# A change to a kernel

A Trainium2 kernel in raw Bass. Each change is traced through the code before it is run; then its result is given, and at the end why.

## The inputs

From the reference program:

~~~python
D_MODEL = 1024
BATCH = 1
SEQ = 1024
DEPTH = 1
DEC_BATCH = 1
DEC_SEQ = 32
PAST_LEN = 2048
CHUNK = 64
N_META = 16
D_LRU = 512
LRU_BLOCKS = 8
LRU_BLOCK = D_LRU // LRU_BLOCKS
CONV_W = 4
LRU_C = 8.0
MLSTM_HEADS = 4
MLSTM_HEAD_DIM = 128
D_MLSTM = MLSTM_HEADS * MLSTM_HEAD_DIM
D_MIX = D_LRU + D_MLSTM
D_IN = 2 * D_LRU + 4 * D_MLSTM + 2 * MLSTM_HEADS
PEER_HEADS = 8
PEER_KEYS = 128
PEER_EXPERTS = PEER_KEYS * PEER_KEYS
PEER_QDIM = 256
PEER_HALF = PEER_QDIM // 2
PEER_TOPK = 16
PEER_BLOCK = 128
EPS = 1e-6
kernel_name = 'hymba_rglru_mlstm_peer_stream_step'
~~~

The reference program's inputs, by name, type and shape:

~~~text
x_prompt: float32 [1, 1024, 1024]
x_sample: float32 [1, 32, 1024]
state_conv: float32 [1, 1, 3, 512]
state_lru: float32 [1, 1, 512]
state_mlstm_c: float32 [1, 1, 4, 128, 128]
state_mlstm_n: float32 [1, 1, 4, 128]
state_mlstm_m: float32 [1, 1, 4]
meta_tokens: float32 [16, 1024]
w_in: float32 [1, 1024, 3080]
b_gates: float32 [1, 8]
conv_w: float32 [1, 4, 512]
conv_b: float32 [1, 512]
lru_wa: float32 [1, 8, 64, 64]
lru_ba: float32 [1, 512]
lru_wx: float32 [1, 8, 64, 64]
lru_bx: float32 [1, 512]
lru_lambda: float32 [1, 512]
mlstm_norm: float32 [1, 512]
w_out: float32 [1, 1024, 1024]
norm_mix: float32 [1, 1024]
norm_ffn: float32 [1, 1024]
peer_wq: float32 [1, 1024, 2048]
peer_keys1: float32 [1, 128, 128]
peer_keys2: float32 [1, 128, 128]
peer_u: float32 [1, 16384, 1024]
peer_v: float32 [1, 16384, 1024]
norm_final: float32 [1024]
~~~

## The kernel

This version passes the check below. Parts that the changes do not touch are left out, as marked.

~~~python
import numpy as np
import concourse.bass as bass
from concourse import mybir
from contextlib import ExitStack
D_MODEL = 1024
SEQ = 1024
SAMPLE = 32
META = 16
D_LRU = 512
HEADS = 4
HEAD = 128
CONV_W = 4
D_IN = 2 * D_LRU + 4 * HEADS * HEAD + 2 * HEADS
PEER_HEADS = 8
TOPK = 16
P = 128
CM = D_MODEL // P
FT = D_LRU // P
BLOCKS = SEQ // P
EPS = 1e-6
GELU_CUBIC = 0.044715
# ... lines 22 to 28 stand in the diff
VECS = 5 * FT + CM
MASKED = -1.0e30
HEAD_TICKS = TOPK
BLOCK_TICKS = PEER_HEADS * HEAD_TICKS
COPY_LAG = 2
QUERY_TICKS = 7
# ... lines 35 to 40 stand in the diff
T_XL, T_GATES, T_GL, T_Q, T_K, T_V, T_O = 37, 43, 45, 52, 59, 66, 73
T_CONV = 44
T_ROWS = 46
T_GELU = 51
T_LRU = 55
T_CHUNK = 74
# ... lines 47 to 52 stand in the diff
MIXER_LEAD = 3
def spread(ap, axis, n):
    shape = list(ap.shape)
    shape[axis] = n
    return ap.to_broadcast(shape)
def is_count(v, number):
    return isinstance(v, int) and v == number
def program(nc, x_prompt, x_sample, meta, w_in, vecs, conv_w, b_gates, lru_wa, lru_wx, w_out, ffn_row, final_row,
            wq, keys, peer_u, peer_v, conv0, lru0, c0, m0, y_prompt, y_sample, conv_out, lru_out, c_out, m_out):
    fp32, u32 = mybir.dt.float32, mybir.dt.uint32
    ALU, ACT, AX = mybir.AluOpType, mybir.ActivationFunctionType, mybir.AxisListType
    ctx = ExitStack()
    with ctx:
        def sb(name, shape, dt=fp32):
            return ctx.enter_context(nc.sbuf_tensor(name, shape, dt))
        def sem(name):
            return ctx.enter_context(nc.semaphore(name))
        win = sb("win", [P, CM, D_IN])
        wout = sb("wout", [P, CM, D_MODEL])
# ... lines 72 to 79 stand in the diff
        ident = sb("ident", [P, P])
        mask = sb("mask", [P, P])
        rep = sb("rep", [P, SAMPLE])
        iota = sb("iota", [P, TOPK])
        ones4 = sb("ones4", [HEADS, 1])
        eps = sb("eps", [P, 1])
        neg = sb("neg", [P, 2 * FT])
        nbf = sb("nbf", [HEADS, 1])
        decay_c = sb("decay_c", [P, 2 * FT])
        sp_t = sb("sp_t", [P, 6, FT])
        ring = sb("ring", [P, RING, D_MODEL])
        idx = sb("idx", [P, PEER_HEADS * TOPK], u32)
        gate = sb("gate", [P, PEER_HEADS * TOPK])
        dots = sb("dots", [P, PEER_HEADS * TOPK])
        coef = dots
        gl_a = sb("gl_a", [P, TOPK])
        gl_b = sb("gl_b", [P, TOPK])
        wv = sb("wv", [P, SETS, SAMPLE])
# ... lines 98 to 104 stand in the diff
        xl = sb("xl", [P, FT, CONV_W - 1 + P])
        G = sb("G", [P, FT, P])
        xc = sb("xc", [P, FT, P])
        qk = sb("qk", [P, 2 * FT, P])
        t34 = sb("t34", [P, 2 * FT, P])
        vt = sb("vt", [P, HEADS, HEAD + 1])
        kw = sb("kw", [P, HEADS, HEAD])
        C = sb("C", [P, HEADS, HEAD + 1])
        hst = sb("hst", [P, FT])
        mst = sb("mst", [HEADS, 1])
        dg4 = sb("dg4", [HEADS, HEADS])
        cols = sb("cols", [P, 5, HEADS])
        den = sb("den", [P, HEADS])
        stat = sb("stat", [P, 9])
        hstat = sb("hstat", [P, HEADS])
        tops = sb("tops", [P, 2, TOPK])
        topi = sb("topi", [P, 2, TOPK], u32)
        ci = sb("ci", [P, 3, TOPK], u32)
        eh = sb("eh", [P, 2, TOPK])
        gmax = sb("gmax", [P, PEER_HEADS])
        gsum = sb("gsum", [P, PEER_HEADS])
        qT, kT = qk[:, 0:FT, :], qk[:, FT:2 * FT, :]
        sigo = qk[:, 0:FT, :]
        t3, t4 = t34[:, 0:FT, :], t34[:, FT:2 * FT, :]
        t1 = xn[:, 0:512].rearrange("p (f t) -> p f t", f=FT)
        t2 = xn[:, 512:1024].rearrange("p (f t) -> p f t", f=FT)
# ... lines 131 to 137 stand in the diff
        choice = kflat
        temps_s, rows_s = ring[:, QUERY_SLOTS + 1, :], ring[:, QUERY_SLOTS + 2, :]
        xT_s = temps_s[:, 0:CM * SAMPLE].rearrange("p (c t) -> p c t", c=CM)
        qrow_s = temps_s[:, 256:512]
        q2_s = temps_s[:, 512:768].rearrange("p (f t) -> p f t", f=2)
        choice_s = ring[:, QUERY_SLOTS, 0:512]
        rowbuf = {"xl": rows_s[:, 0:512], "k": rows_s[:, 512:1024], "gates": temps_s[:, 768:768 + 2 * HEADS],
                  "gl": ring[:, QUERY_SLOTS, 0:512], "q": ring[:, QUERY_SLOTS, 512:1024]}
        BOTH = SAMPLE + META
        def wq_s(ft):
            return ring[:, ft % QUERY_SLOTS, :].rearrange("p (c t) -> p c t", c=CM)
        acc = ctx.enter_context(nc.psum_tensor("acc", [P, D_MODEL], fp32))
        xcur = ctx.enter_context(nc.psum_tensor("xcur", [P, D_MODEL], fp32))
        bank = [ctx.enter_context(nc.psum_tensor(f"bank{b}", [P, 512], fp32)) for b in range(4)]
        bA, bB, bC, bD = bank
        def by4(b):
            return b[:, :].rearrange("p (f t) -> p f t", f=FT)
        def pair(b):
            return b[:, 0:2 * (HEAD + 1)].rearrange("p (h e) -> p h e", h=2)
        s_small = sem("s_small")
        s_rows_bc = sem("s_rows_bc")
        s_state_in = sem("s_state_in")
        s_win = [sem(f"s_win{g}") for g in range(7)]
# ... lines 161 to 166 stand in the diff
        s_y_out = sem("s_y_out")
        s_state_out = sem("s_state_out")
        s_blocks = sem("s_blocks")
        s_const = sem("s_const")
        s_pool = sem("s_pool")
        s_setup = sem("s_setup")
        s_setup_e, s_setup_l, s_setup_a = sem("s_setup_e"), sem("s_setup_l"), sem("s_setup_a")
        s_reset = sem("s_reset")
        s_xcur = sem("s_xcur")
        s_dot, s_arg, s_gexp, s_coef = sem("s_dot"), sem("s_arg"), sem("s_gexp"), sem("s_coef")
        s_wv, s_vsum, s_acc0 = sem("s_wv"), sem("s_vsum"), sem("s_acc0")
        s_idx_ps, s_idxv, s_coef_ps, s_coefv, s_takes = sem("s_idx_ps"), sem("s_idxv"), sem("s_coef_ps"), sem("s_coefv"), sem("s_takes")
        s_acc_out, s_rstd_y, s_y = sem("s_acc_out"), sem("s_rstd_y"), sem("s_y")
        s_xn, s_xt_ps, s_xt = sem("s_xn"), sem("s_xt_ps"), sem("s_xt")
        s_xl_ps, s_xl, s_xc = sem("s_xl_ps"), sem("s_xl"), sem("s_xc")
        s_gl_ps, s_gl, s_gl_arg, s_gl_exp = sem("s_gl_ps"), sem("s_gl"), sem("s_gl_arg"), sem("s_gl_exp")
        s_ri_ps, s_ri_exp, s_ri1, s_i, s_r, s_a, s_m2, s_mult, s_lru = (sem(f"s_{n}") for n in ("ri_ps", "ri_exp", "ri1", "i", "r", "a", "m2", "mult", "lru"))
        s_q_ps, s_q, s_k_ps, s_k, s_v_ps, s_v = (sem(f"s_{n}") for n in ("q_ps", "q", "k_ps", "k", "v_ps", "v"))
        s_g_ps, s_fneg, s_fabs, s_fln, s_mrow, s_rows = (sem(f"s_{n}") for n in ("g_ps", "fneg", "fabs", "fln", "mrow", "rows"))
        s_dg, s_cols_ps, s_cols, s_bc_ps, s_qd, s_wmask, s_w = (sem(f"s_{n}") for n in ("dg", "cols_ps", "cols", "bc_ps", "qd", "wmask", "w"))
        s_kt_ps, s_kw, s_s_ps, s_p, s_num_ps, s_num, s_c_ps, s_c = (sem(f"s_{n}") for n in ("kt_ps", "kw", "s_ps", "p", "num_ps", "num", "c_ps", "c"))
        s_o_ps, s_o, s_o1, s_so, s_hsq, s_hrs, s_ym, s_ym_ps, s_ymT = (sem(f"s_{n}") for n in ("o_ps", "o", "o1", "so", "hsq", "hrs", "ym", "ym_ps", "ymT"))
        s_out_ps, s_h2, s_rstd2, s_xn2, s_x2_ps, s_x2 = (sem(f"s_{n}") for n in ("out_ps", "h2", "rstd2", "xn2", "x2_ps", "x2"))
        s_qp_ps, s_q2, s_score, s_topk, s_gmax, s_gate, s_sel = (sem(f"s_{n}") for n in ("qp_ps", "q2", "score", "topk", "gmax", "gate", "sel"))
        s_qs_tile, s_qrow, s_qs_ps, s_q2s, s_score_s = (sem(f"s_{n}") for n in ("qs_tile", "qrow", "qs_ps", "q2s", "score_s"))
        s_rows_ps, s_rowbuf = sem("s_rows_ps"), sem("s_rowbuf")
        s_ffn_ps = sem("s_ffn_ps")
        s_pool_turn, s_dve_turn, s_sp_turn = sem("s_pool_turn"), sem("s_dve_turn"), sem("s_sp_turn")
        s_dve, s_act = sem("s_dve"), sem("s_act")
        def streams_before(b):
            return 0 if b is None else b + 1
# ... lines 198 to 242 left out
        def spread_of(b):
            return b[:, 0:GROUPS * TOPK].rearrange("p (g j) -> p g j", g=GROUPS)
# ... lines 245 to 258 left out
        def _(sp):
            w_cols = w_in.rearrange("(c p) n -> p c n", p=P)
            def load_win(g):
                lo, hi = 512 * g, min(512 * g + 512, D_IN)
                sp.dma_start(win[:, :, lo:hi], w_cols[:, :, lo:hi]).then_inc(s_win[g], 16)
            def held():
                sp.sem_inc(s_sp_turn, 1)
            def load_wq(b, tiles):
                for ft in tiles:
                    if ft < 2:
                        sp.wait_ge(s_ym_ps, streams_before(b) + 1)
                    else:
                        sp.wait_ge(s_qp_ps, b * 16 + ft - 1)
                    held()
                    sp.dma_start(wq_buf[ft % 2][:, :, :], wq[ft]).then_inc(s_wq[ft % 2], 16)
            def store_states(stream, v, w):
                sp.wait_ge(s_lru, v + 1)
                sp.dma_start(conv_out[stream], xl[:, :, 0:CONV_W - 1]).then_inc(s_state_out, 16)
                sp.dma_start(lru_out[stream], hst[:, :]).then_inc(s_state_out, 16)
                sp.wait_ge(s_c, v + 1)
                sp.dma_start(c_out[stream], C[:, :, :]).then_inc(s_state_out, 16)
                sp.dma_start(m_out[stream], mst[:, :]).then_inc(s_state_out, 16)
            def store_y(b, dst):
                sp.wait_ge(s_y, streams_before(b) + 1)
                held()
                sp.dma_start(dst, xn[0:n_experts(b), :]).then_inc(s_y_out, 16)
            def load_x(b, block):
                sp.wait_ge(s_xcur, streams_before(b))
                held()
                sp.wait_ge(s_y_out, 16 * b)
                held()
                sp.dma_start(xn[:, :], block).then_inc(s_x, 16)
            sp.dma_start(xn[0:SAMPLE, :], x_sample).then_inc(s_x, 16)
            sp.dma_start(xn[SAMPLE:BOTH, :], meta).then_inc(s_x, 16)
            sp.dma_start(vec[:, :], vecs).then_inc(s_small, 16)
            sp.dma_start(cw[:, :, :], conv_w).then_inc(s_small, 16)
            sp.dma_start(bg[:, :], b_gates).then_inc(s_small, 16)
            sp.dma_start(keysT[:, :, :], keys).then_inc(s_small, 16)
            load_win(0)
            sp.dma_start(xl[:, :, 0:CONV_W - 1], conv0).then_inc(s_state_in, 16)
            sp.dma_start(hst[:, :], lru0).then_inc(s_state_in, 16)
            sp.dma_start(C[:, :, :], c0).then_inc(s_state_in, 16)
            sp.dma_start(mst[:, :], m0).then_inc(s_state_in, 16)
            for half in range(2):
                lo = half * 64
                sp.dma_start(wa[lo:lo + 64, :, :], lru_wa[half]).then_inc(s_blocks, 16)
# ... lines 305 to 330 stand in the diff
            sp.wait_ge(s_y_out, 16 * (BLOCKS + 1))
        @block.gpsimd
        def _(pool):
            pool.memset(ident[:, :], 0.0).then_inc(s_pool, 1)
            pool.memset(mask[:, :], 0.0).then_inc(s_pool, 1)
            pool.memset(rep[:, :], 0.0).then_inc(s_pool, 1)
            pool.memset(ones4[:, :], 1.0).then_inc(s_const, 1)
# ... lines 338 to 341 left out
            pool.wait_ge(s_pool, 3)
            pool.affine_select(out=ident[:, :], in_=ident[:, :], compare_op=ALU.not_equal, fill=1.0, base=0,
# ... lines 344 to 346 left out
            for q in range(COPIES):
                pool.affine_select(out=rep[:, :], in_=rep[:, :], compare_op=ALU.not_equal, fill=1.0,
                                   base=-SAMPLE * q, pattern=[[-1, SAMPLE]], channel_multiplier=1).then_inc(s_pool, 1)
                pool.wait_ge(s_pool, 4 + q)
            U, V = 0, 1
            def gathers(order, held):
# ... lines 353 to 355 left out
                for which, b, e in order:
# ... lines 357 to 365 left out
                    if b is None and which == U and e == QUERY_SLOTS:
                        pool.wait_ge(s_sel, SAMPLE // TOPK)
# ... lines 368 to 388 left out
        def _(pe):
            def mm(out, lhsT, rhs, start=True, stop=True):
                return nc.tensor.matmul(out, lhsT, rhs, start=start, stop=stop)
# ... lines 392 to 399 left out
            def project_part(v, n, b, lo, part, name):
# ... lines 401 to 404 left out
                if part == FT - 1:
                    pe.wait_ge(s_rowbuf, rows_count(name))
                    mine = tokens_of(v, n)
# ... lines 408 to 410 left out
            def mixer(v, w, n, full, tick, b=None):
                if tick == T_XT:
# ... lines 413 to 417 left out
                    if looped(v):
                        pe.wait_ge(s_q2, (w - 1) * 16)
# ... lines 420 to 444 left out
                if tick == T_GATES + 1:
                    if n == P:
                        last = project(bB[0:HEADS, P:P + n], D_IN - HEADS, HEADS, n)
                    else:
                        pe.wait_ge(s_rowbuf, rows_count("gates"))
                        mine = tokens_of(v, n)
# ... lines 451 to 508 left out
                if tick == T_V + 1:
# ... lines 510 to 517 left out
                    mm(bD[:, 16:20], spread(ones4[:, :], 1, P), dg4[:, :]).then_inc(s_cols_ps, 1)
# ... lines 519 to 568 left out
                if tick - T_OUT in OUT_PARTS:
# ... lines 570 to 576 left out
                    for half in range(2):
                        last = mm(bank[half][0:n, :], y, wout[:, c, 512 * half:512 * half + 512], start=c == 0, stop=c == CM - 1)
                    if c == CM - 1:
                        last.then_inc(s_out_ps, 1)
                if tick == T_NORM2 - 1:
                    if is_count(v, 0):
                        pe.wait_ge(s_rows_bc, 32)
                    pe.wait_ge(s_ymT, w + 1)
                    pe.wait_ge(s_c, v + 1)
# ... lines 586 to 592 stand in the diff
                    for c in range(CM):
                        last = nc.tensor.transpose(by4(bank[2 + c // 4])[:, c % 4, 0:n], xn[0:n, c * P:(c + 1) * P], ident[0:n, 0:n])
                    last.then_inc(s_x2_ps, 1)
            def query(b, head, step):
                half, part = divmod(step, 2)
                if not 0 <= step < 4:
                    return
                ft = 2 * head + half
# ... lines 601 to 613 stand in the diff
                    last.then_inc(s_qp_ps, 1)
                else:
                    if half == 0 and head >= 1:
                        pe.wait_ge(s_topk, heads_before(b) + head)
                    pe.wait_ge(s_q2, b * 16 + ft + 1)
                    mm(bA[:, P * half:P * half + P], q2[:, half, :], keysT[:, half, :]).then_inc(s_score, 1)
            def query_sample(tick):
                ft = tick - T_SAMPLE_Q
                if 0 <= ft < 2 * PEER_HEADS:
                    if ft == 0:
                        pe.wait_ge(s_x2, 1)
                    pe.wait_ge(s_wq_s[ft % QUERY_SLOTS], ft // QUERY_SLOTS * 16 + 16)
                    group, at = divmod(ft, 2 * COPIES)
                    q, half = divmod(at, 2)
                    out = acc[SAMPLE * q:SAMPLE * q + SAMPLE, 512 * group + P * half:512 * group + P * half + P]
                    for c in range(CM):
                        last = mm(out, xT_s[:, c, :], wq_s(ft)[:, c, :], start=c == 0, stop=c == CM - 1)
                    last.then_inc(s_qs_tile, 1)
                for group in range(2):
                    if tick == T_SAMPLE_Q + 8 * group + 9:
                        pe.wait_ge(s_qrow, group + 1)
                        for half in range(2):
                            last = nc.tensor.transpose(acc[:, 512 * group + 256 + P * half:512 * group + 256 + P * half + P],
                                                       qrow_s[:, P * half:P * half + P], ident[:, :])
                        last.then_inc(s_qs_ps, 1)
                    if tick == T_SAMPLE_Q + 8 * group + 11:
                        pe.wait_ge(s_q2s, group + 1)
# ... lines 641 to 646 stand in the diff
                pe.wait_ge(s_topk, 2)
                for half in range(2):
                    last = mm(acc[0:n, 512 * half:512 * half + 512], ident[0:n, 0:n], h[0:n, 512 * half:512 * half + 512], stop=False)
                last.then_inc(s_acc0, 1)
            def add_residual(b, tick):
                g = tick - T_RESIDUAL
                if not 0 <= g < GROUPS:
                    return
                if g == 0:
                    pe.wait_ge(s_h2, streams_before(b) + 1)
                for half in range(2):
                    lo = SAMPLE * ((g + GROUPS // 2 * half) % GROUPS)
                    last = mm(acc[lo:lo + SAMPLE, 512 * half:512 * half + 512], ident[:, SAMPLE * g:SAMPLE * g + SAMPLE],
                              h[:, 512 * half:512 * half + 512], start=False, stop=False)
                if g == GROUPS - 1:
# ... lines 662 to 668 stand in the diff
                    pe.wait_ge(s_takes, 1)
                pe.wait_ge(s_sel, heads_before(b) + head + 1)
                at = spread_tick(head)
                if at >= 2:
                    copied = b * PEER_HEADS + (at - 2) // TOPK
                else:
                    copied = (b - 1) * PEER_HEADS + (min(at, 0) + BLOCK_TICKS - 2) // TOPK
# ... lines 676 to 678 left out
            def spread_coef(b, g, tick, more):
                pe.wait_ge(s_coef, heads_before(b) + g + 1)
                if spread_bank(tick) is bB:
                    at = TOPK * g + TOPK + 1
                    seen = sum(1 for head in range(PEER_HEADS) if spread_tick(head) <= at)
                    if b < BLOCKS - 1:
                        seen += sum(1 for head in range(PEER_HEADS) if spread_tick(head) + BLOCK_TICKS <= at)
# ... lines 686 to 696 left out
            def expert_sum(b, j):
# ... lines 698 to 701 left out
                final = j == n - 1 if b is None else j >= n - GROUPS
                opens = b is not None and j < GROUPS
                if b is not None and j == 0:
                    pe.wait_ge(s_acc_out, streams_before(b))
                for half in range(2):
                    lo = 0 if b is None else SAMPLE * ((j + GROUPS // 2 * half) % GROUPS)
# ... lines 708 to 723 left out
            for tick in range(T_MIXER, BLOCK_TICKS):
                mixer(0, 0, SAMPLE, True, tick)
            for tick in range(T_MIXER, BLOCK_TICKS):
# ... lines 727 to 729 left out
            for step in range(LAG + MIXER_LEAD):
                if MIXER_LEAD <= step < SAMPLE - LAG + MIXER_LEAD:
                    expert_sum(None, step - MIXER_LEAD)
                for t in range(T_MIXER + MIXER_PACE * step, T_MIXER + MIXER_PACE * (step + 1)):
                    mixer(2, 1, P, True, t)
                    for head in range(PEER_HEADS):
                        if t < BLOCK_TICKS:
                            query(0, head, t - query_start(head))
                        if t < BLOCK_TICKS and t - BLOCK_TICKS == spread_tick(head):
                            spread_choice(0, head)
            for tick in range(LAG):
                expert_sum(None, SAMPLE - LAG + tick)
# ... lines 742 to 747 stand in the diff
                for tick in range(LAG):
                    expert_sum(b, P - LAG + tick)
                    if tick == 1:
                        spread_coef(b, PEER_HEADS - 1, tick, False)
# ... lines 752 to 760 stand in the diff
                    spread_coef(b, PEER_HEADS - 1, tick, False)
        @block.scalar
        def _(act):
            count = [0]
            def link(ins):
                count[0] += 1
                ins.then_inc(s_act, 1)
                act.wait_ge(s_act, count[0])
# ... lines 769 to 771 left out
            def a(out, in_, func, **kw):
                return nc.scalar.activation(out, in_, func, **kw)
            def rstd(n, col, width):
                link(a(stat[0:n, col + 1:col + 2], stat[0:n, col:col + 1], ACT.Ln, scale=1.0 / width, bias=eps[0:n, :]))
                return a(stat[0:n, col + 2:col + 3], stat[0:n, col + 1:col + 2], ACT.Exp, scale=-0.5)
# ... lines 777 to 779 left out
            def rows_out(b, width, name):
                act.wait_ge(s_rows_ps, rows_count(name))
                a(rowbuf[name][0:BOTH, :], b[0:BOTH, 0:width], ACT.Copy).then_inc(s_rowbuf, 1)
            def mixer(v, w, n, full, tick):
# ... lines 784 to 795 left out
                if full and tick == T_NORM:
                    act.wait_ge(s_x, 32 if is_count(v, 0) else 16 * v + 16)
# ... lines 798 to 803 left out
                    a(xn[0:m, :], xn[0:m, :], ACT.Copy, scale=stat[0:m, 2:3]).then_inc(s_xn, 1)
# ... lines 805 to 810 left out
                if tick == T_XL + 5:
# ... lines 812 to 816 left out
                    a(xl[:, :, CONV_W - 1:CONV_W - 1 + n], by4(bA)[:, :, 0:n], ACT.Copy).then_inc(s_xl, 1)
                if tick == T_ROWS - 1:
# ... lines 819 to 822 left out
                    a(rows[0][:, 0:n], bB[0:HEADS, P:P + n], ACT.Identity, scale=-1.0, bias=nbf[:, :]).then_inc(s_fneg, 1)
# ... lines 824 to 827 left out
                if full and tick == T_GELU:
                    act.wait_ge(s_gl_ps, w + 1)
                    a(G[:, :, 0:n], by4(bC)[:, :, 0:n], ACT.Copy)
                    a(t3[:, :, 0:n], by4(bC)[:, :, 0:n], ACT.Square).then_inc(s_gl, 1)
# ... lines 832 to 835 left out
                if tick == T_ROWS + 3:
# ... lines 837 to 839 left out
                    a(rows[4][:, 0:n], rows[4][:, 0:n], ACT.Exp, scale=-1.0, bias=mst[:, :]).then_inc(s_rows, 1)
                if full and tick == T_Q + 6:
                    act.wait_ge(s_q_ps, w + 1)
                    a(qT[:, :, 0:n], by4(bD)[:, :, 0:n], ACT.Copy).then_inc(s_q, 1)
                if tick == T_K + 7:
                    act.wait_ge(s_k_ps, v + 1)
                    a(kT[:, :, 0:n], by4(bC)[:, :, 0:n], ACT.Copy, scale=float(HEAD) ** -0.5).then_inc(s_k, 1)
# ... lines 847 to 862 left out
                if full and tick == T_V + 6:
                    act.wait_ge(s_v_ps, projected(v))
                    a(vt[0:m, :, 0:HEAD], by4(bB)[0:m, :, :], ACT.Copy).then_inc(s_v, 1)
# ... lines 866 to 869 left out
                if tick == T_V + 5:
                    act.wait_ge(s_cols_ps, v + 1)
                    a(cols[tokens_of(v, n), 0:3, :], bD[tokens_of(v, n), 0:12].rearrange("p (a h) -> p a h", a=3), ACT.Copy)
                    a(cols[:, 4, :], bD[:, 16:20], ACT.Copy).then_inc(s_cols, 1)
# ... lines 874 to 879 left out
                if full and tick == T_CHUNK + 6:
# ... lines 881 to 883 left out
                    a(sigo[0:n, :, :], by4(bD)[0:n, :, :], ACT.Exp, scale=-1.0).then_inc(s_o, 1)
# ... lines 885 to 896 left out
                if full and tick == T_NORM2 + 1:
                    act.wait_ge(s_h2, w + 1)
                    link(a(xn[0:n, :], h[0:n, :], ACT.Square, accum_out=stat[0:n, 3:4]))
                    rstd(n, 3, D_MODEL).then_inc(s_rstd2, 1)
                if full and tick == T_NORM2 + 4:
# ... lines 902 to 904 left out
                    a(to[:, 4:8, 0:n], by4(bD)[:, :, 0:n], ACT.Copy).then_inc(s_x2, 1)
# ... lines 906 to 909 left out
            def query(b, head, step):
                half = (step - 1) // 2
                if step in (1, 3):
                    ft = 2 * head + half
                    act.wait_ge(s_qp_ps, b * 16 + ft + 1)
                    if ft >= 2:
                        act.wait_ge(s_score, b * 16 + ft - 1)
                    a(q2[:, half, :], bank[2 + half][:, 0:P], ACT.Copy).then_inc(s_q2, 1)
                if step == 8:
                    weigh(head, heads_before(b) + head + 1)
            def query_sample(tick):
                for group in range(2):
                    if tick == T_SAMPLE_Q + 8 * group + 8:
                        act.wait_ge(s_qs_tile, 8 * group + 8)
                        a(qrow_s, acc[:, 512 * group:512 * group + 256], ACT.Copy).then_inc(s_qrow, 1)
                    if tick == T_SAMPLE_Q + 8 * group + 10:
                        act.wait_ge(s_qs_ps, group + 1)
                        a(q2_s[:, :, :], acc[:, 512 * group + 256:512 * group + 512].rearrange("p (f t) -> p f t", f=2),
                          ACT.Copy).then_inc(s_q2s, 1)
                    if tick == T_SAMPLE_Q + 8 * group + 15:
                        weigh(PEER_HEADS - 2 + group, group + 1)
            def take_over(b):
                act.wait_ge(s_xn2, streams_before(b) + 1)
                act.wait_ge(s_x2, streams_before(b) + 1)
# ... lines 934 to 948 left out
            def spread_coef(b, g, tick):
                act.wait_ge(s_coef_ps, b * PEER_HEADS + g + 1)
                act.wait_ge(s_wv, experts_before(b))
                for q in range(COPIES):
                    mine = slice(SAMPLE * q, SAMPLE * q + SAMPLE)
# ... lines 954 to 956 left out
            def weights(b, j):
# ... lines 958 to 965 left out
                if b is not None or j >= SETS:
                    act.wait_ge(s_vsum, experts_before(b) + j - SETS + 1)
                a(wv[:, j % SETS, :], rep[:, :], ACT.Copy, scale=at).then_inc(s_wv, 1)
# ... lines 969 to 979 left out
            def square_sums(b):
# ... lines 981 to 983 left out
                act.wait_ge(s_acc_out, streams_before(b) + 1)
# ... lines 985 to 987 left out
                rstd(n, 6, D_MODEL).then_inc(s_rstd_y, 1)
# ... lines 989 to 994 left out
            def beside(b, tick, more):
                for head in range(PEER_HEADS):
                    query(b, head, tick + BLOCK_TICKS - query_start(head))
# ... lines 998 to 1006 left out
            a(sp_t[:, 1, :], sp_t[:, 1, :], ACT.Exp, scale=-1.0).then_inc(s_setup_e, 1)
            act.wait_ge(s_setup_e, 1)
            a(sp_t[:, 2, :], sp_t[:, 1, :], ACT.Ln, bias=1.0).then_inc(s_setup_l, 1)
# ... lines 1010 to 1019 stand in the diff
            for step in range(LAG + MIXER_LEAD):
                if step == MIXER_LEAD:
                    gelu_exp(None, 0)
                if MIXER_LEAD <= step < SAMPLE - LAG + MIXER_LEAD:
                    weights(None, step - MIXER_LEAD)
                for t in range(T_MIXER + MIXER_PACE * step, T_MIXER + MIXER_PACE * (step + 1)):
                    mixer(2, 1, P, True, t)
                    for head in range(PEER_HEADS):
                        if t < BLOCK_TICKS:
# ... lines 1029 to 1031 left out
            for tick in range(LAG):
                weights(None, SAMPLE - LAG + tick)
# ... lines 1034 to 1057 left out
            b = BLOCKS - 1
            for tick in range(LAG, BLOCK_TICKS):
# ... lines 1060 to 1063 left out
                beside(b, tick, False)
            for tick in range(LAG):
                if tick == 0:
                    gelu_exp(b, PEER_HEADS - 1)
                weights(b, P - LAG + tick)
                if tick == 1:
                    spread_coef(b, PEER_HEADS - 1, tick)
            take_sums(b)
            square_sums(b)
        @block.vector
        def _(dve):
            count = [0]
            def link(ins):
                count[0] += 1
                ins.then_inc(s_dve, 1)
                dve.wait_ge(s_dve, count[0])
                return ins
# ... lines 1081 to 1085 left out
            tt, ts, stt = dve.tensor_tensor, dve.tensor_scalar, dve.scalar_tensor_tensor
            def setup():
                dve.wait_ge(s_small, 64)
                link(ts(sp_t[:, 0, :], vec[:, lam], -1.0, None, ALU.mult))
                stt(sp_t[:, 1, :], sp_t[:, 0, :], -1.0, sp_t[:, 0, :], ALU.mult, ALU.max).then_inc(s_setup_a, 1)
                ts(neg[:, :], vec[:, 0:2 * FT], -1.0, None, ALU.mult)
# ... lines 1092 to 1106 left out
                link(stt(ln, sp_t[:, 0, :], 0.0, ln, ALU.max, ALU.add))
                ts(decay_c[:, 0:FT], ln, -8.0, None, ALU.mult)
                ts(decay_c[:, FT:2 * FT], ln, 16.0, None, ALU.mult).then_inc(s_setup, 1)
            def top16(values, work, out_v, out_i):
                link(dve.max(out_v[:, 0:8], values))
                link(dve.match_replace(work, out_v[:, 0:8], values, -3.0e38))
                link(dve.max(out_v[:, 8:16], work))
                dve.max_index(out_i[:, 0:8], out_v[:, 0:8], values)
                return link(dve.max_index(out_i[:, 8:16], out_v[:, 8:16], work))
            def choose(scores, temp, hh, chosen, step):
                less, sums = temp[:, 0:TOPK * TOPK], temp[:, TOPK * TOPK:2 * TOPK * TOPK]
                square = [P, 2, TOPK, TOPK]
                hits = temp.rearrange("p (w k j) -> p w k j", w=2, k=TOPK)
                mine = slice(TOPK * hh, TOPK * hh + TOPK)
                if step == 0:
                    top16(scores[0], less[:, 0:P], tops[:, 0, :], topi[:, 0, :])
                if step == 1:
                    top16(scores[1], less[:, P:2 * P], tops[:, 1, :], topi[:, 1, :])
                    tt(sums.rearrange("p (a b) -> p a b", a=TOPK), spread(tops[:, 0, :].unsqueeze(2), 2, TOPK),
                       spread(tops[:, 1, :].unsqueeze(1), 1, TOPK), ALU.add).then_inc(s_topk, 1)
                best, among = gate[:, mine], ci[:, 0, :]
                if step == 2:
                    dve.wait_ge(s_topk, chosen)
                    held()
                    link(dve.max(best[:, 0:8], sums))
                    link(dve.match_replace(less, best[:, 0:8], sums, -3.0e38))
                    link(dve.max(best[:, 8:16], less))
                if step == 3:
                    dve.max_index(among[:, 0:8], best[:, 0:8], sums)
                    link(dve.max_index(among[:, 8:16], best[:, 8:16], less))
                    ts(gmax[:, hh:hh + 1], best[:, 0:1], -1.0, None, ALU.mult).then_inc(s_gmax, 1)
                    ts(ci[:, 1, :], among, 4, None, ALU.logical_shift_right)
                    link(ts(ci[:, 2, :], among, TOPK - 1, None, ALU.bitwise_and))
                if step == 4:
                    link(tt(hits, ci[:, 1:3, :].unsqueeze(3).to_broadcast(square),
                            iota[:, :].unsqueeze(1).unsqueeze(1).to_broadcast(square), ALU.is_equal))
                    link(tt(hits, hits, topi[:, :, :].unsqueeze(2).to_broadcast(square), ALU.mult))
                if step == 5:
                    link(dve.tensor_reduce(eh[:, :, :], hits, AX.X, ALU.add))
                    link(stt(ef[:, :], eh[:, 0, :], float(P), eh[:, 1, :], ALU.mult, ALU.add))
                    dve.tensor_copy(idx[:, mine], ef[:, :]).then_inc(s_sel, 1)
            def query(b, head, step):
# ... lines 1149 to 1154 left out
                if step == 5:
                    if head >= PEER_HEADS - SAMPLE // TOPK:
                        dve.wait_ge(s_vsum, SAMPLE)
                pair_of = [bA[:, P * half:P * half + P] for half in range(2)]
                choose(pair_of, choice, head, heads_before(b) + head + 1, step)
            def spread_choice(b, head):
                dve.wait_ge(s_idx_ps, b * PEER_HEADS + head + 1)
                for q in range(COPIES):
                    mine = slice(SAMPLE * q, SAMPLE * q + SAMPLE)
# ... lines 1164 to 1174 left out
            def mixer(v, w, n, full, tick):
# ... lines 1176 to 1193 left out
                if tick == T_ROWS:
                    dve.wait_ge(s_fneg, v + 1)
                    stt(rows[1][:, 0:n], rows[0][:, 0:n], -1.0, rows[0][:, 0:n], ALU.mult, ALU.max).then_inc(s_fabs, 1)
                if tick == T_ROWS + 2:
# ... lines 1198 to 1203 left out
                    tt(rows[0][:, 0:n], rows[2][:, 0:n], rows[4][:, 0:n], ALU.add).then_inc(s_mrow, 1)
                if full and tick == T_GELU + 1:
# ... lines 1206 to 1208 left out
                    ts(t3[:, :, 0:n], t3[:, :, 0:n], -26.0, None, ALU.max).then_inc(s_gl_arg, 1)
# ... lines 1210 to 1212 left out
                if tick == T_ROWS + 4:
                    dve.wait_ge(s_rows, v + 1)
                    link(dve.tensor_copy(mst[:, :], rows[0][:, n - 1:n]))
                    ts(dg4[:, :], ident[0:HEADS, 0:HEADS], rows[4][:, n - 1:n], None, ALU.mult).then_inc(s_dg, 1)
                if tick == T_LRU + 2:
                    dve.wait_ge(s_ri_exp, v + 1)
                    ts(t1[:, :, 0:n], t1[:, :, 0:n], 2.0 ** 60, 1.0, ALU.min, ALU.add)
                    ts(t2[:, :, 0:n], t2[:, :, 0:n], 2.0 ** 60, 1.0, ALU.min, ALU.add).then_inc(s_ri1, 1)
# ... lines 1221 to 1236 left out
                if tick == T_LRU + 11:
                    link(dve.copy_predicated(t1[:, :, 0:n], t4[:, :, 0:n].bitcast(u32), by4(bA)[:, :, 0:n]))
                    ts(t1[:, :, 0:n], t1[:, :, 0:n], 2.0 ** -60, None, ALU.max).then_inc(s_m2, 1)
# ... lines 1240 to 1252 left out
                if tick == T_V + 7:
                    dve.wait_ge(s_kt_ps, v + 1)
                    dve.wait_ge(s_cols, v + 1)
                    mine = tokens_of(v, n)
                    tt(kw[mine, :, :], by4(bC)[mine, :, :], spread(cols[mine, 2, :].unsqueeze(2), 2, HEAD), ALU.mult).then_inc(s_kw, 1)
                if full and tick == T_CHUNK + 1:
                    dve.wait_ge(s_bc_ps, w + 1)
                    tt(t3[0:n, :, 0:n], by4(bA)[0:n, :, 0:n], spread(mask[0:n, 0:n].unsqueeze(1), 1, HEADS), ALU.add).then_inc(s_wmask, 1)
                    dve.wait_ge(s_q, w + 1)
                    tt(t2[:, :, 0:n], by4(bB)[:, :, 0:n], qT[:, :, 0:n], ALU.mult).then_inc(s_qd, 1)
                if full and tick == T_CHUNK + 5:
                    dve.wait_ge(s_w, w + 1)
                    dve.wait_ge(s_s_ps, w + 1)
                    tt(t3[0:n, :, 0:n], t3[0:n, :, 0:n], by4(bC)[0:n, :, 0:n], ALU.mult).then_inc(s_p, 1)
                if full and tick == T_CHUNK + 8:
                    dve.wait_ge(s_o, w + 1)
                    ts(sigo[0:n, :, :], sigo[0:n, :, :], 2.0 ** 60, 1.0, ALU.min, ALU.add).then_inc(s_o1, 1)
# ... lines 1270 to 1294 left out
                if tick == T_CHUNK + 14:
                    link(tt(t1[0:n, :, :], t1[0:n, :, :], sigo[0:n, :, :], ALU.mult))
                    dve.wait_ge(s_hrs, w + 1)
                    tt(t1[0:n, :, :], t1[0:n, :, :], spread(hstat[0:n, :].unsqueeze(2), 2, HEAD), ALU.mult).then_inc(s_ym, 1)
# ... lines 1299 to 1311 left out
            def dot(b, e):
                slot, arrived = row_of(0, b, e)
                if e == 0:
                    dve.wait_ge(s_xcur, streams_before(b) + 1)
                dve.wait_ge(s_row[slot], arrived)
                row = ring[:, slot, :]
                stt(row, row, 1.0, xcur[:, :], ALU.mult, ALU.mult, accum_out=dots[:, column(b, e):column(b, e) + 1]).then_inc(s_dot, 1)
            def gelu_arg(b, g):
# ... lines 1320 to 1322 left out
                link(tt(gl_a[:, :], d, d, ALU.mult))
                link(stt(gl_a[:, :], gl_a[:, :], 1.0 / GELU_CUBIC, d, ALU.add, ALU.mult))
                ts(gl_a[:, :], gl_a[:, :], -25.5 / GELU_CUBIC, None, ALU.max).then_inc(s_arg, 1)
                dve.wait_ge(s_gate, heads_before(b) + g + 1)
                link(tt(gl_b[:, :], d, gate[:, first:first + TOPK], ALU.mult))
            def coefficients(b, g):
                dve.wait_ge(s_gexp, heads_before(b) + g + 1)
                tt(coef[:, column(b, TOPK * g):column(b, TOPK * g) + TOPK], gl_a[:, :], gl_b[:, :], ALU.mult).then_inc(s_coef, 1)
            def dots_of(b, e):
                dot(b, e)
                if e % TOPK == TOPK - 1:
# ... lines 1334 to 1342 stand in the diff
                    if tick == spread_tick(head) + COPY_LAG:
                        spread_choice(b, head)
                if more:
                    mixer(b + 3, b + 2, P, True, tick)
                    for head in range(PEER_HEADS):
                        query(b + 1, head, tick - query_start(head))
                        if tick - BLOCK_TICKS == spread_tick(head) + COPY_LAG:
# ... lines 1350 to 1352 left out
            for tick in range(T_MIXER, BLOCK_TICKS):
                mixer(0, 0, SAMPLE, True, tick)
# ... lines 1355 to 1358 left out
            dve.memset(mst[:, :], 0.0).then_inc(s_reset, 1)
# ... lines 1360 to 1365 left out
            for step in range(LAG + MIXER_LEAD):
                if step == MIXER_LEAD:
                    coefficients(None, 0)
                if MIXER_LEAD <= step < SAMPLE - LAG + MIXER_LEAD:
                    dots_of(None, LAG + step - MIXER_LEAD)
                for t in range(T_MIXER + MIXER_PACE * step, T_MIXER + MIXER_PACE * (step + 1)):
                    mixer(2, 1, P, True, t)
                    for head in range(PEER_HEADS):
                        if t < BLOCK_TICKS:
                            query(0, head, t - query_start(head))
                        if t < BLOCK_TICKS and t - BLOCK_TICKS == spread_tick(head) + COPY_LAG:
# ... lines 1377 to 1380 left out
                    coefficients(0, 0)
                if tick == 0:
                    coefficients(None, 1)
                beside(0, tick, False)
# ... lines 1385 to 1391 stand in the diff
                        coefficients(b, tick // TOPK - 1)
                    beside(b, tick, True)
                for tick in range(LAG):
# ... lines 1395 to 1397 left out
                    if tick == TOPK:
                        coefficients(b + 1, 0)
                    beside(b + 1, tick, False)
# ... lines 1401 to 1407 stand in the diff
                    coefficients(b, tick // TOPK - 1)
                beside(b, tick, False)
            coefficients(b, PEER_HEADS - 1)
# ... lines 1411 to 1466 left out
~~~

## The check

Each version is built for the chip and then run in the instruction-level simulator with its race detector on. The run must end, and the outputs must be finite and agree with the reference within bounds. A version can fail by a data race, a semaphore race, a deadlock, NaN or inf, wrong values, a read of memory that it has not written, or a refusal by the build. The simulator fills memory that was never written with NaN and refuses most reads of bytes that still belong to an earlier tile. The race detector takes semaphore waits and drains, with what follows from them, as order. Queue order serves between TensorE's matmuls and transposes, except in the row-tile case below; on another engine it does not order a compute instruction's write after an earlier compute instruction's read, whatever the distance. It also counts as data races, when nothing orders them, two engines on one PSUM bank and 32-partition quadrant, reads included; two matmuls from different row tiles of one tiling mode into one bank and quadrant; and two Pool instructions in which different Q7 cores both read or both write the same 16 partitions, the cores being counted from each operand's start partition. A wait on an engine's compute instruction covers its earlier compute instructions. Most reads of SBUF or PSUM bytes last written under another tensor's name are refused, padding included.

## Change 1, to the kernel above

~~~diff
--- before.py
+++ after.py
@@ -22,7 +22,9 @@
 GELU_SCALE = -2.0 * (2.0 / np.pi) ** 0.5
 COPIES = P // SAMPLE
 RING = 10
-SETS = 4
+SETS = 8
+KEPT = 2
+MOVED = 2 * PEER_HEADS - KEPT
 LAG = TOPK + 2
 GROUPS = P // SAMPLE
 QUERY_SLOTS = 5
@@ -35,6 +37,7 @@
 T_PICK = 10
 T_NORM, T_XT, T_XT_OUT = 30, 35, 36
 T_RESIDUAL = LAG + GROUPS
+T_FINAL = LAG + 3
 PARTS = (0, 2, 4, 5)
 WIDE_PARTS = (0, 2, 3, 5)
 OUT_PARTS = WIDE_PARTS + tuple(7 + t for t in WIDE_PARTS)
@@ -47,6 +50,7 @@
 T_OUT = 91
 T_NORM2 = 105
 T_QUERY0 = 110
+FINAL_HEAD = -(-(T_FINAL + 1 + BLOCK_TICKS - T_QUERY0) // QUERY_TICKS)
 T_MIXER = T_NORM
 T_SAMPLE_Q = 30
 MIXER_PACE = 5
@@ -72,8 +76,8 @@
         wa = sb("wa", [P, FT, P // 2])
         wx = sb("wx", [P, FT, P // 2])
         keysT = sb("keysT", [P, 2, P])
-        ffn = sb("ffn", [CM, P])
-        final_bc = sb("final_bc", [P, D_MODEL])
+        norms = sb("norms", [SAMPLE + CM, P])
+        ffn, final = norms[0:CM, :], norms[SAMPLE:SAMPLE + CM, :]
         vec = sb("vec", [P, VECS])
         cw = sb("cw", [P, FT, CONV_W])
         bg = sb("bg", [HEADS, 2])
@@ -98,7 +102,7 @@
         idxv = sb("idxv", [P, P], u32)
         coefv = sb("coefv", [P, P])
         ef = sb("ef", [P, TOPK])
-        takes = sb("takes", [P, GROUPS, P])
+        takes = sb("takes", [P, P])
         h = sb("h", [P, D_MODEL])
         xn = sb("xn", [P, D_MODEL])
         xT = sb("xT", [P, CM, P])
@@ -131,7 +135,7 @@
         ba, bx, lam, mnorm, convb = (slice(FT * a, FT * a + FT) for a in range(5))
         nmix = slice(5 * FT, 5 * FT + CM)
         wq_buf = [qk, t34]
-        wq_kept = sb("wq_kept", [P, CM, P])
+        wq_kept = sb("wq_kept", [P, KEPT, CM, P])
         q2 = G
         kflat = kw[:, :, :].rearrange("p h d -> p (h d)")
         rows = [kflat[0:HEADS, P * r:P * r + P] for r in range(4)] + [xl[0:HEADS, f, CONV_W - 1:CONV_W - 1 + P] for f in range(2)]
@@ -161,6 +165,7 @@
         s_wout = sem("s_wout")
         s_x = sem("s_x")
         s_wq_kept = sem("s_wq_kept")
+        s_final_ps = sem("s_final_ps")
         s_wq = [sem("s_wq0"), sem("s_wq1")]
         s_wq_s = [sem(f"s_wq_s{r}") for r in range(QUERY_SLOTS)]
         s_row = [sem(f"s_row{r}") for r in range(RING)]
@@ -305,26 +310,25 @@
                 sp.dma_start(wx[lo:lo + 64, :, :], lru_wx[half]).then_inc(s_blocks, 16)
             for g in (6, 1, 2, 3, 4, 5):
                 load_win(g)
-            sp.dma_start(ffn[:, :], ffn_row.rearrange("o (c n) -> (o c) n", c=CM)).then_inc(s_rows_bc, 16)
-            sp.dma_start(final_bc[:, :], spread(final_row, 0, P)).then_inc(s_rows_bc, 16)
+            sp.dma_start(ffn, ffn_row.rearrange("o (c n) -> (o c) n", c=CM)).then_inc(s_rows_bc, 16)
+            sp.dma_start(final, final_row.rearrange("o (c n) -> (o c) n", c=CM)).then_inc(s_rows_bc, 16)
             sp.dma_start(wout[:, :, :], w_out.rearrange("(c p) n -> p c n", p=P)).then_inc(s_wout, 16)
             for ft in range(QUERY_SLOTS):
                 sp.dma_start(wq_s(ft), wq[ft]).then_inc(s_wq_s[ft], 16)
-            sp.dma_start(wq_kept[:, :, :], wq[2 * PEER_HEADS - 1]).then_inc(s_wq_kept, 16)
+            for k in range(KEPT):
+                sp.dma_start(wq_kept[:, k, :, :], wq[MOVED + k]).then_inc(s_wq_kept, 16)
             store_states(0, 0, 0)
             for ft in range(QUERY_SLOTS, 2 * PEER_HEADS):
                 sp.wait_ge(s_qs_tile, ft - QUERY_SLOTS + 1)
                 sp.dma_start(wq_s(ft), wq[ft]).then_inc(s_wq_s[ft % QUERY_SLOTS], 16)
             sp.wait_ge(s_lru, 2)
             sp.dma_start(xn[:, :], x_prompt[0:P, :]).then_inc(s_x, 16)
-            load_wq(0, range(14))
+            load_wq(0, range(MOVED))
             store_y(None, y_sample)
             for b in range(BLOCKS - 1):
                 load_x(b + 1, x_prompt[b * P + P:b * P + 2 * P, :])
-                load_wq(b, range(14, 15))
-                load_wq(b + 1, range(14))
+                load_wq(b + 1, range(MOVED))
                 store_y(b, y_prompt[b * P:b * P + P, :])
-            load_wq(BLOCKS - 1, range(14, 15))
             store_states(1, BLOCKS + 1, BLOCKS)
             store_y(BLOCKS - 1, y_prompt[(BLOCKS - 1) * P:BLOCKS * P, :])
             sp.wait_ge(s_state_out, 128)
@@ -586,7 +590,7 @@
                     if b is not None:
                         pe.wait_ge(s_coefv, b * PEER_HEADS + 6)
                     for c in range(CM):
-                        last = mm(by4(bank[2 + c // 4])[:, c % 4, :], spread(ident[0:CM, c:c + 1], 1, P), ffn[:, :])
+                        last = mm(by4(bank[2 + c // 4])[:, c % 4, :], spread(ident[0:CM, c:c + 1], 1, P), ffn)
                     last.then_inc(s_ffn_ps, 1)
                 if tick == T_NORM2 + 3:
                     pe.wait_ge(s_xn2, w + 1)
@@ -601,13 +605,15 @@
                 if part == 0:
                     if ft == 0:
                         pe.wait_ge(s_x2, streams_before(b) + 1)
+                    if ft == 2 * FINAL_HEAD:
+                        pe.wait_ge(s_y, b + 1)
                     if ft >= 2:
                         pe.wait_ge(s_q2, b * 16 + ft - 1)
-                    if ft == 2 * PEER_HEADS - 1:
-                        pe.wait_ge(s_wq_kept, 16)
-                        tile = wq_kept
+                    if ft >= MOVED:
+                        pe.wait_ge(s_wq_kept, 16 * KEPT)
+                        tile = wq_kept[:, ft - MOVED, :, :]
                     else:
-                        pe.wait_ge(s_wq[half], b * 16 * (PEER_HEADS - half) + 16 * head + 16)
+                        pe.wait_ge(s_wq[half], 16 * (b * len(range(half, MOVED, 2)) + head + 1))
                         tile = wq_buf[half]
                     for c in range(CM):
                         last = mm(bank[2 + half][:, 0:P], tile[:, c, :], xT[:, c, :], start=c == 0, stop=c == CM - 1)
@@ -641,6 +647,15 @@
                         for half in range(2):
                             last = mm(acc[:, 512 * group + P * half:512 * group + P * half + P], q2_s[:, half, :], keysT[:, half, :])
                         last.then_inc(s_score_s, 1)
+            def spread_final(b):
+                if is_count(b, BLOCKS - 1):
+                    pe.wait_ge(s_q2, b * 16 + 16)
+                else:
+                    after = 0 if b is None else b + 1
+                    pe.wait_ge(s_q2, after * 16 + 2 * FINAL_HEAD)
+                for c in range(CM):
+                    last = mm(by4(bank[2 + c // 4])[:, c % 4, :], spread(ident[SAMPLE:SAMPLE + CM, SAMPLE + c:SAMPLE + c + 1], 1, P), final)
+                last.then_inc(s_final_ps, 1)
             def take_up(b):
                 n = n_experts(b)
                 pe.wait_ge(s_h2, streams_before(b) + 1)
@@ -662,7 +677,7 @@
                     last.then_inc(s_acc0, 1)
             def spread_rows(out, values, done):
                 for g in range(GROUPS):
-                    last = mm(spread_of(out)[:, g, :], takes[:, g, :], values)
+                    last = mm(spread_of(out)[:, g, :], takes[SAMPLE * g:SAMPLE * g + SAMPLE, :], values[SAMPLE * g:SAMPLE * g + SAMPLE, :])
                 last.then_inc(done, 1)
             def spread_choice(b, head):
                 if is_count(b, 0) and head == 0:
@@ -742,6 +757,8 @@
                 beside(0, tick, False)
             for b in range(BLOCKS - 1):
                 for tick in range(LAG, BLOCK_TICKS):
+                    if tick == T_FINAL:
+                        spread_final(b - 1 if b else None)
                     expert_sum(b, tick - LAG)
                     add_residual(b, tick)
                     beside(b, tick, True)
@@ -752,9 +769,12 @@
                     beside(b + 1, tick, False)
             b = BLOCKS - 1
             for tick in range(LAG, BLOCK_TICKS):
+                if tick == T_FINAL:
+                    spread_final(b - 1)
                 expert_sum(b, tick - LAG)
                 add_residual(b, tick)
                 beside(b, tick, False)
+            spread_final(b)
             for tick in range(LAG):
                 expert_sum(b, P - LAG + tick)
                 if tick == 1:
@@ -1010,10 +1030,8 @@
             for tick in range(T_MIXER, BLOCK_TICKS):
                 mixer(0, 0, SAMPLE, True, tick)
             take_over(None)
-            for g in range(GROUPS):
-                last = a(takes[:, g, :].rearrange("p (q t) -> p q t", q=COPIES),
-                         spread(ident[:, SAMPLE * g:SAMPLE * g + SAMPLE].unsqueeze(1), 1, COPIES), ACT.Copy)
-            last.then_inc(s_takes, 1)
+            act.wait_ge(s_pool, 3 + COPIES)
+            a(takes[:, :].rearrange("p (q t) -> p q t", q=COPIES), spread(rep[:, :].unsqueeze(1), 1, COPIES), ACT.Copy).then_inc(s_takes, 1)
             for tick in range(T_MIXER, BLOCK_TICKS):
                 mixer(1, 1, META, False, tick)
                 query_sample(tick)
@@ -1334,9 +1352,12 @@
                     gelu_arg(b, e // TOPK)
             def finish(b):
                 n = n_experts(b)
+                dve.wait_ge(s_final_ps, streams_before(b) + 1)
                 dve.wait_ge(s_rstd_y, streams_before(b) + 1)
-                y = xn[0:n, :]
-                stt(y, y, stat[0:n, 8:9], final_bc[0:n, :], ALU.mult, ALU.mult).then_inc(s_y, 1)
+                for half in range(2):
+                    y = xn[0:n, 512 * half:512 * half + 512]
+                    last = stt(y, y, stat[0:n, 8:9], bank[2 + half][0:n, :], ALU.mult, ALU.mult)
+                last.then_inc(s_y, 1)
             def beside(b, tick, more):
                 for head in range(PEER_HEADS):
                     query(b, head, tick + BLOCK_TICKS - query_start(head))
@@ -1385,7 +1406,7 @@
             for b in range(BLOCKS - 1):
                 restart()
                 for tick in range(LAG, BLOCK_TICKS):
-                    if tick == LAG + 3:
+                    if tick == T_FINAL:
                         finish(b - 1 if b else None)
                     dots_of(b, tick)
                     if tick % TOPK == 0:
@@ -1401,7 +1422,7 @@
             restart()
             b = BLOCKS - 1
             for tick in range(LAG, BLOCK_TICKS):
-                if tick == LAG + 3:
+                if tick == T_FINAL:
                     finish(b - 1)
                 dots_of(b, tick)
                 if tick % TOPK == 0:
~~~

### Trace

1. Hunks in order.
- `SETS` goes 4 to 8 (`wv` doubles); `KEPT = 2`, `MOVED = 14`.
- `T_FINAL = LAG + 3 = 21`; `FINAL_HEAD = ceil((21 + 1 + 128 - 110) / 7) = ceil(40/7) = 6`.
- `ffn` and `final` become rows 0:8 and 32:40 of `norms` [40, 128]; `final_bc` goes.
- `takes` shrinks from [P, 4, P] to [P, P]; `wq_kept` grows to [P, 2, 8, P]; new `s_final_ps`.
- SP: loads of `ffn`, `final`, two kept tiles; `load_wq` covers tiles 0..13 and the tile-14 loads go.
- PE `query`: new wait on `s_y`, new counts for `s_wq_kept` and `s_wq`.
- New `spread_final` writes banks bC and bD, called at tick 21 and after the last block's `range(LAG, BLOCK_TICKS)` loop.
- `spread_rows` now slices `takes` and `values` at partitions 32g:32g+32.
- ACT builds `takes` from `rep` behind `s_pool`.
- DVE `finish` reads bC and bD behind `s_final_ps`.

2. SBUF space per partition. `wv` gains 4 x 32 x 4 = 512 bytes, `wq_kept` gains 4096, `final_bc` frees 4096, `takes` frees 2048 - 512 = 1536, `norms` keeps the 512 of `ffn`. The net is 1024 bytes less, so space does not stop the build.

3. DMA counts. `s_wq[half]` now receives 7 loads per block for either half, since `len(range(0,14,2)) = len(range(1,14,2)) = 7`. For b = 0, head 0 the wait is 16; for b = 1, head 0 it is 16 x 8 = 128, the eighth load; for b = 7, head 6 it is 16 x 56, the last. Could two loads of one half be in flight together? Load ft waits `s_qp_ps >= b*16 + ft - 1`, which follows the matmuls of tile ft - 2, and those waited for that tile's load. Loads 0 and 1 of block b + 1 wait on `s_ym_ps` of a later mixer pass. `s_wq_kept` is waited at 32, the full count of both loads. `s_rows_bc` still totals 32 and `pe.wait_ge(s_rows_bc, 32)` comes in the first mixer pass, long before `spread_final`. The removed `load_wq(b, range(14, 15))` takes away a wait on `s_qp_ps` that guarded only its own write into `qk`.

4. The read of `rep` on ACT. `s_pool` gets 3 from the memsets and then 1 per `rep` select, with waits at 4, 5, 6, 7 in between. `3 + COPIES = 7` is the value after the fourth select. Lines 344 to 346 are left out, but the loop's own waits `4 + q` show that no other increment lies between. The select sets `rep[p, t] = 1` where p - 32q - t = 0, so `rep[p, t] = 1` for t = p mod 32. The writer is covered by that wait.

5. Values of `spread_rows`. Before: `takes[p, g, q*32+t] = ident[p, 32g+t]`, so output row q*32+t of group g was `values[32g+t]`. Now `takes[32g+k, q*32+t] = rep[32g+k, t]`, which is 1 for k = t, and the product with `values[32g:32g+32]` gives `values[32g+t]` again. The arithmetic is unchanged. Both operands start at the same partition, 0, 32, 64 or 96.

6. Tiling of `spread_rows`. The contraction was 128 partitions, one full-array tile for all four matmuls. It is now 32 partitions starting at 32g. The Trainium skill, page "TensorE: Matmul & The Clock Gate", states that the row of the tile position comes from where the operands start in SBUF, and that K = 32 slices at 32i land in distinct row groups and run concurrently. So g = 0..3 are four row tiles of one mode, 32 rows by 128 columns.

7. Where do they write? `spread_of(out)` is `b[:, 0:GROUPS * TOPK]` viewed as [p, 4, 16]: g = 0 writes columns 0:16, g = 1 columns 16:32, g = 2 columns 32:48, g = 3 columns 48:64, all in the one bank `out`, on all 128 partitions, hence all four quadrants. Does anything separate them? The loop is `last = mm(...)` four times and `last.then_inc(done, 1)` once, with no wait between trips. The Trainium skill, page "PSUM — Partial Sum Buffer", states that different row tiles cannot access one bank at the same time, that software must synchronise them, and that disjoint columns do not help. The check withholds queue order across row tiles and counts such a pair as a data race. The first pair, g = 0 and g = 1, arises in the first call, `spread_choice(0, head)` in the `step` loop or the first `beside`, and in every later call from `spread_choice` and `spread_coef`. The calls into `spread_rows` stand in left-out lines, but the function and its bank view are printed.

8. `spread_final` operands. `ident[32:40, 32+c]` spread to 128 columns selects row c of `final` at partitions 32:40; output `by4(bank[2 + c // 4])[:, c % 4, :]` holds `final_row[c*128:(c+1)*128]`, matching columns `512*half` onward in `finish`. All eight matmuls use the row tile at 32. The `ffn` spread uses the row tile at 0 into the same banks, but `s_xn2`, `s_x2` and `s_q2` waits lie between it and the next `spread_final`, and `s_y` and `s_q2` waits between `spread_final` and the next `ffn` spread. `finish` has one PSUM tensor input per instruction, which is allowed.

9. Reuse of bC and bD. With `query_start(head)` near 110 + 7 x head (its line is left out), head 5 starts at 145, tick 17 of the `LAG` loop, with its half 1 at step 2 (147, tick 19) and the copy at step 3 (tick 20). `spread_final` at tick 21 waits `s_q2 >= after*16 + 12`, the copy of tile 11, which frees both banks. Head 6 starts at 152, tick 24, and waits `s_y >= b + 1`: for b = 0 that is `finish(None)`, for b = 7 it is `finish(6)`, value 8. DVE issues `finish` at tick 21 and needs only `s_final_ps` and `s_rstd_y`, so no cycle shows. The last call waits `s_q2 >= 7*16 + 16 = 128`, and `s_final_ps` reaches 9 as `finish(7)` needs. Whether `spread_bank` hands bC or bD to `spread_coef` near these ticks is decided in lines left out.

10. `SETS = 8`. `weights` waits `s_vsum >= experts_before(b) + j - 7`, the reader of slot j mod 8; 128 and 32 are both multiples of 8, so slot numbering stays aligned across blocks. The PE side is left out.

11. Weighing. Counts, space and values hold in steps 2 to 5 and 8 to 10. Step 7 gives four back-to-back matmuls from different row tiles into one bank and the same quadrants, independent of schedule, and met before the first `spread_final`. A build refusal of the row tile at partition 96 is not supported by the printed rules. The forecast is a data race on the PSUM bank written by `spread_rows`.

Verdict before the run: it fails with a data race (chance of passing: 5 in 100).

### Result

The version failed with a data race.

~~~text
PsumBankConflict: PSUM bank conflict (core 0): PE WRITE(bank1) and the earlier PE WRITE(bank1) both use PSUM bank 5, partitions 0-31, and nothing orders them: the earlier instruction is PE instruction #658 and engine PE is only synchronized with PE instructions through #648. PSUM collision: two Tensor Engine matmuls from different row tiles (stationary operands at SBUF partitions 0 and 32, tiling mode 32x128) write the same PSUM bank quadrant (partitions 0-127 and 0-127) without ordering. The PE array runs different row tiles of one tiling mode concurrently; on trn2 this is NRT error 1004 (PSUM_COLLISION) at 4 or more fp32 columns per matmul and silently wrong sums at 1-2 columns.
Prior Instruction I-12058 :  PE Matmult wait:S[s_sel]>=3 out=[dt.float32@bank1_set:[[512, 128], [1, 16]]] in=[dt.float32@ef_set:[[16, 32], [1, 16]], dt.float32@takes_set:[[128, 32], [1, 128]]] start_tensor_calc=True stop_tensor_calc=True tile_size=(32, 128) tile_position=(0, 0) 
Current Instruction I-12059 :  PE Matmult out=[dt.float32@bank1_set+16:[[512, 128], [1, 16]]] in=[dt.float32@ef_set+512:[[16, 32], [1, 16]], dt.float32@takes_set+4096:[[128, 32], [1, 128]]] start_tensor_calc=True stop_tensor_calc=True tile_size=(32, 128) tile_position=(32, 0) 
~~~

## Trying a fix

Step 7 found it: instructions I-12058 and I-12059 are g = 0 and g = 1 of `spread_rows`, at tile positions (0, 0) and (32, 0) of size (32, 128), on `bank1`. Order must reach g = 3 too, so a completed semaphore wait between trips keeps the small `takes`.

~~~diff
--- before.py
+++ after.py
@@ -167,4 +167,5 @@
         s_wq_kept = sem("s_wq_kept")
         s_final_ps = sem("s_final_ps")
+        s_row_tile = sem("s_row_tile")
         s_wq = [sem("s_wq0"), sem("s_wq1")]
         s_wq_s = [sem(f"s_wq_s{r}") for r in range(QUERY_SLOTS)]
@@ -676,7 +677,12 @@
                 if g == GROUPS - 1:
                     last.then_inc(s_acc0, 1)
+            row_tiles = [0]
             def spread_rows(out, values, done):
                 for g in range(GROUPS):
                     last = mm(spread_of(out)[:, g, :], takes[SAMPLE * g:SAMPLE * g + SAMPLE, :], values[SAMPLE * g:SAMPLE * g + SAMPLE, :])
+                    if g < GROUPS - 1:
+                        row_tiles[0] += 1
+                        last.then_inc(s_row_tile, 1)
+                        pe.wait_ge(s_row_tile, row_tiles[0])
                 last.then_inc(done, 1)
             def spread_choice(b, head):
~~~

Each of the first three row tiles now completes before the next is issued, and the fourth still raises `done`. Only TensorE raises and waits on `s_row_tile`, always after issuing the matmul, so the count cannot deadlock. One more semaphore is used. The remaining risk is a hidden fault in the `spread_final` and `finish` use of bC and bD, where the bank choice of `spread_coef` is not printed. Chance of passing: 77 in 100.

The patched version failed with a data race.

~~~text
RaceCondition: Single-core race (core 0)
WRITE(xn) without proper synchronization with prior op READ(xn) that updates s_y_out to 128, but this WRITE only waited on s_y_out >= 112. The prior op is SDMA packets on HWDGE queue of SP (qSPDynamicHW) engines 0,1,2,3,4,5,6,7,8,9,10,11,12,13,14,15 (#173 on engine 0).
Prior Instruction I-507 :  SP DMACopy out=[dt.float32@y_prompt_set+786432:[[1024, 128], [1, 1024]]] in=[dt.float32@xn_set:[[1024, 128], [1, 1024]]] queue=qSPDynamicHW mode=Copy oob_is_err=True cce_op=AluOpType.bypass single_packet=False ant_dge_precooked=True  update:S[s_y_out]+=16
Current Instruction I-25967 : ACT Activation wait:S[s_vsum]>=1056 out=[dt.float32@xn_set:[[1024, 128], [1, 512]]] in=[dt.float32@acc_set:[[1024, 128], [1, 512]], 0, 1, 0] func=ActivationFunctionType.Copy 
~~~

### A second try, on top of the first

The bank conflict is gone; a fault it hid now shows. Prior I-507 is the store of `y_prompt` from row 768 (786432 / 1024), `store_y(6)`, which raises `s_y_out` to 128. Current I-25967 copies `acc` into `xn`, likely in `take_sums(7)`, knowing only 112, the wait in `load_x(7, ...)`. Later blocks' `load_x` covered every earlier store, but none follows `store_y(6)`. Formerly the tile-14 load of `load_wq(BLOCKS - 1, range(14, 15))` followed it in the same rings, so its landed writes implied the store's reads, and TensorE waited for it. The change removed that load, the only such link. ScalarE must wait for the eighth store, 16 * `BLOCKS` = 128, before `take_sums(b)` for the last block; restoring the load would undo `KEPT`.

~~~diff
--- before.py
+++ after.py
@@ -1093,4 +1093,5 @@
                 if tick == 1:
                     spread_coef(b, PEER_HEADS - 1, tick)
+            act.wait_ge(s_y_out, 16 * BLOCKS)
             take_sums(b)
             square_sums(b)
~~~

The wait counts the sample store and blocks 0 to 6, eight stores of 16. The ninth increment comes only after `finish(7)`, which needs ScalarE past this wait, so the count is exact. `store_y(6)` needs only `finish(6)` and the block-7 tile loads queued before it, all independent of this wait, so no cycle forms. The remaining risk is the last `spread_final` or values in left-out parts that the race stopped short of. Chance of passing: 88 in 100.

The patched version passed the check.

The pass confirms that both orders were missing: between the row tiles of `spread_rows`, and between the store of block 6 and the last write of `xn`. That the write stands in `take_sums`, a left-out body, was a guess. Both patches cure, and `takes`, `KEPT` and `spread_final` stay. TensorE now waits three times per `spread_rows` call, and ScalarE waits for the store. The patched version was not run on a chip.

## Why change 1 failed

The first fault is decided by a rule of the Trainium skill, page "PSUM — Partial Sum Buffer": different row tiles cannot access one bank at the same time, and software must synchronise them. Before the change all four matmuls of `spread_rows` contracted over 128 partitions, one row tile, so TensorE queue order sufficed. On a chip the page gives error 1004 at 4 or more fp32 columns per matmul, and each of these writes 16.

The second fault rests on a rule of DMA order. Within one ring a later packet's write comes after an earlier packet's read, so the removed tile-14 load, once waited for, also proved that the store queued before it had read `xn`. With the load gone, no wait in this kernel gave that proof before ScalarE's write; the store's own full count on `s_y_out` gives it.

The trace in hindsight. Steps 6 and 7 decided the first fault: they derived the row tiles from the operands' start partitions and found one bank, the same quadrants and no wait.

The trace named no second fault. Step 3 weighed the removed `load_wq(b, range(14, 15))` only by its wait on `s_qp_ps` and its write into `qk`. It did not ask which earlier DMA the load followed in its rings. For blocks 0 to 5 a later `load_x` waits for the store of `xn`; after `store_y(6)` there is no `load_x`, so the removed load had carried that order.

Steps 4, 9 and 10 leaned on left-out lines, and step 9 left `spread_bank` open. The patched version ran to the end and passed, `spread_final`, `finish` and `SETS = 8` included. It also bears out step 11 on the build, which accepts the row tile at partition 96.

To carry over. When a change narrows matmul operands to partition slices that fall in different row tiles, read each row tile from the operands' start partition and check whether two matmuls from different row tiles of one tiling mode write one PSUM bank and quadrant with no semaphore wait or drain to order them; disjoint columns do not separate them. When a change removes a DMA, ask also which earlier DMA of the same queue its completion had proved to be read, and whether another wait still covers that read, in the last block too.
